# A change to a kernel

A Trainium2 kernel in Tile. Each change is traced through the code before it is run; then its result is given, and at the end why.

## The inputs

From the reference program:

~~~python
D_MODEL = 1024
BATCH = 1
SEQ = 256
DEPTH = 1
N_MEM = 256
ATTN_HEADS = 8
HEAD_DIM = 64
D_ATTN = ATTN_HEADS * HEAD_DIM
D_CONV = D_MODEL - D_ATTN
CONV_WIDTH = 31
Q_BLOCK = 128
MEM_HEADS = 4
MEM_HEAD_DIM = D_MODEL // MEM_HEADS
N_GROUPS = 4
EXPERTS_PER_GROUP = 8
N_EXPERTS = N_GROUPS * EXPERTS_PER_GROUP
TOP_K_IN_GROUP = 2
D_EXPERT = D_MODEL // 2
EPS = 1e-6
OFF_Q = 0
OFF_K = OFF_Q + D_ATTN
OFF_V = OFF_K + D_ATTN
OFF_F = OFF_V + D_ATTN
OFF_C = OFF_F + ATTN_HEADS
D_IN = OFF_C + 2 * D_CONV
kernel_name = "hybrid_fox_conformer_hmoe_block"
_drawn_inputs = setup_inputs
def setup_inputs(seed: int = 0) -> dict:
    key = jax.random.key(seed)
    ks = iter(jax.random.split(key, 32))
    f32 = jnp.float32
    def nrm(shape, fan_in):
        return jax.random.normal(next(ks), shape, f32) * (fan_in ** -0.5)
    def gain(shape):
        return 1.0 + 0.02 * jax.random.normal(next(ks), shape, f32)
    def small(shape):
        return 0.01 * jax.random.normal(next(ks), shape, f32)
    L = DEPTH
    return {
        "x": jax.random.normal(next(ks), (BATCH, SEQ, D_MODEL), f32),
        "mem": jax.random.normal(next(ks), (BATCH, N_MEM, D_MODEL), f32),
        "norm_mix_g": gain((L, D_MODEL)),
        "w_in": nrm((L, D_MODEL, D_IN), D_MODEL),
        "b_forget": jax.random.uniform(next(ks), (L, ATTN_HEADS), f32, 1.0, 6.0),
        "b_glu": small((L, 2 * D_CONV)),
        "w_dw": nrm((L, CONV_WIDTH, D_CONV), CONV_WIDTH),
        "b_dw": small((L, D_CONV)),
        "conv_ln_g": gain((L, D_CONV)),
        "conv_ln_b": small((L, D_CONV)),
        "attn_out_g": gain((L, D_ATTN)),
        "w_out": nrm((L, D_ATTN + D_CONV, D_MODEL), D_ATTN + D_CONV),
        "norm_mem_g": gain((L, D_MODEL)),
        "mem_norm_g": gain((L, D_MODEL)),
        "w_mq": nrm((L, D_MODEL, D_MODEL), D_MODEL),
        "w_mkv": nrm((L, D_MODEL, 2 * D_MODEL), D_MODEL),
        "w_mo": nrm((L, D_MODEL, D_MODEL), D_MODEL),
        "norm_ffn_g": gain((L, D_MODEL)),
        "w_route_group": nrm((L, D_MODEL, N_GROUPS), D_MODEL),
        "b_route_group": small((L, N_GROUPS)),
        "w_route_expert": nrm((L, N_GROUPS, D_MODEL, EXPERTS_PER_GROUP), D_MODEL),
        "b_route_expert": small((L, N_GROUPS, EXPERTS_PER_GROUP)),
        "w_gate": nrm((L, N_EXPERTS, D_MODEL, D_EXPERT), D_MODEL),
        "w_up": nrm((L, N_EXPERTS, D_MODEL, D_EXPERT), D_MODEL),
        "w_down": nrm((L, N_EXPERTS, D_EXPERT, D_MODEL), D_EXPERT),
        "final_g": gain((D_MODEL,)),
    }
def setup_inputs(seed=0):
    import zlib
    import numpy as np
    out = dict(_drawn_inputs(seed))
    spreads = {}
    factors = {'b_glu': 3.1,
     'b_dw': 3.665,
     'conv_ln_b': 4.497,
     'norm_mem_g': 4.624,
     'mem_norm_g': 5.375,
     'b_route_group': 25.176,
     'b_route_expert': 55.86,
     'final_g': 7.86,
     'norm_ffn_g': 8.0}
    for name, (base, spread) in spreads.items():
        noise = np.random.default_rng([zlib.crc32(name.encode()), seed]).standard_normal(out[name].shape)
        drawn = base * np.exp(spread * noise) if base else spread * noise
        out[name] = __import__('jax').numpy.asarray(drawn.astype(out[name].dtype))
    for name, factor in factors.items():
        out[name] = (out[name] * factor).astype(out[name].dtype)
    return out
~~~

## The kernel

This version passes the check below. Parts that the changes do not touch are left out, as marked.

~~~python
import math
from collections import deque
from contextlib import ExitStack
import concourse.bass as bass
import concourse.tile as tile
from concourse import mybir
from concourse.bass import ds
from concourse.masks import make_identity
F32 = mybir.dt.float32
F32R = mybir.dt.float32r
BF16 = mybir.dt.bfloat16
I32 = mybir.dt.int32
U32 = mybir.dt.uint32
AF = mybir.ActivationFunctionType
OP = mybir.AluOpType
AX = mybir.AxisListType
PSUM = bass.MemoryType.PSUM
P = 128
D = 1024
S = 256
NT = S // P
NJ = D // P
HEADS = 8
DA = 512
DC = 512
CW = 31
MH = 4
NG = 4
EPG = 8
NE = 32
DE = 512
EPS = 1e-6
CAP = 32
NITEM = 2 * S // CAP
NEG = -1.0e30
OFF_K = DA
OFF_V = 2 * DA
OFF_C = 3 * DA + HEADS
VF = 260
SLOT = 8 * VF
NTAP = 12
NPIECE = 6
AHEAD = 80
AHEAD_ATT = 150
NSLOT0 = 9
NSLOT1 = 4
NSLOT2 = 5
NSLOT3 = 4
NWARM = 7
class Ring:
    def __init__(self, tc):
        self.tc = tc
        self.nc = tc.nc
        self.size = {}
        self.first = 0
        self.todo = deque()
        self.free = deque()
        self.live = []
    def grow(self, stack, name, n, floats=2048):
        pool = stack.enter_context(self.tc.tile_pool(name=name, bufs=n, reuse_waits="tile"))
        self.size[pool] = floats
        self.free.extend([pool] * n)
        self.pump(self.first)
    def spare(self):
        pool = self.free.popleft()
        return pool.tile([P, self.size[pool]], F32, tag="w", name="spare")
    def queue(self, key, shape, src):
        self.todo.append((key, shape, src))
    def pump(self, limit=1000):
        while self.todo and self.free and limit:
            limit -= 1
            key, shape, src = self.todo.popleft()
            pool = self.free.popleft()
            n = math.prod(shape)
            assert n <= self.size[pool]
            t = pool.tile([P, self.size[pool]], F32, tag="w", name="w")
            v = t[:, :n]
            if len(shape) == 2:
                v = v.rearrange("p (a b) -> p a b", a=shape[0])
            self.nc.sync.dma_start(v, src)
            self.live.append((key, v, pool))
    def take(self, key):
        for e in self.live:
            if e[0] == key:
                self.live.remove(e)
                return e[1], e[2]
        raise KeyError(key)
    def done(self, pool):
        self.free.append(pool)
        self.pump()
def down_cols(g):
    return [(0, 512), (512, 512)] if g < NE // 4 - 1 else [(0, 512), (512, 256), (768, 256)]
def body(tc, a, out):
    nc = tc.nc
    V, A, G, T = nc.vector, nc.scalar, nc.gpsimd, nc.tensor
# ... lines 96 to 106 left out
    const = top.enter_context(tc.tile_pool(name="const", bufs=1))
    pre_ps = ExitStack()
    ps = pre_ps.enter_context(tc.tile_pool(name="ps", bufs=1, space=PSUM))
    pre = ExitStack()
    prec = pre.enter_context(tc.tile_pool(name="prec", bufs=1, side="right"))
    keep = top.enter_context(tc.tile_pool(name="keep", bufs=1))
    def mm_ps(name, shape=(P, 512)):
        return ps.tile(list(shape), F32, tag="mm", name=name, bufs=4)
    def sc_ps(name, shape=(P, 512)):
        return ps.tile(list(shape), F32, tag="sc", name=name, bufs=2)
    def tr_ps(name, shape=(P, 512)):
        return ps.tile(list(shape), F32, tag="tr", name=name, bufs=2)
    A.preload_act_table_set("natural_log_exp_and_others")
    X = const.tile([P, NT, D], F32, name="X")
    xv = x.rearrange("(i p) d -> p i d", p=P)
    gvec = {}
    def gain(nm, lay, key):
        t = (const if key == "norm_ffn_g" else prec).tile([P, NJ], F32, name="g_" + key)
        nc.sync.dma_start(t, a[nm][0].rearrange(lay, k=NJ))
        gvec[key] = t
    nc.sync.dma_start(X[:, 0], xv[:, 0])
    nc.sync.dma_start(X[:, 1], xv[:, 1])
    gain("norm_mix_g", "(p k) -> p k", "norm_mix_g")
    ident = const.tile([P, P], F32, name="ident")
    make_identity(nc, ident)
    eps_t = const.tile([P, 1], F32, name="eps_t")
    V.memset(eps_t, EPS)
    ones = const.tile([P, P], F32, name="ones")
    V.memset(ones, 1.0)
    onesd = prec.tile([P, P], F32, name="onesd")
    V.memset(onesd, 1.0 / DC)
    U = const.tile([P, P], F32, name="U")
    G.affine_select(out=U, in_=ones, pattern=[[1, P]], compare_op=OP.is_ge, fill=0.0,
                    base=0, channel_multiplier=-1)
    Ub = const.tile([P, P], BF16, name="Ub")
    G.tensor_copy(Ub, U)
    onesb = const.tile([P, P], BF16, name="onesb")
    G.memset(onesb, 1.0)
    cmask = prec.tile([P, 2 * P], F32, name="cmask")
    G.memset(cmask, 0.0)
    G.affine_select(out=cmask[:, P:], in_=cmask[:, P:], pattern=[[-1, P]], compare_op=OP.is_ge,
                    fill=NEG, base=0, channel_multiplier=1)
    iota32 = const.tile([P, NE], F32, name="iota32")
    G.iota(iota32, pattern=[[1, NE]], base=0, channel_multiplier=0,
           allow_small_or_imprecise_dtypes=True)
    iota1 = const.tile([P, CAP], F32, name="iota1")
    G.iota(iota1, pattern=[[1, CAP]], base=1, channel_multiplier=0,
           allow_small_or_imprecise_dtypes=True)
    WR = const.tile([P, NJ, 8 + NE], F32, name="WR")
    G.memset(WR, 0.0)
    BR = const.tile([P, 8 + NE], F32, name="BR")
    G.memset(BR, -3.0e38)
    iotag = const.tile([P, NG, EPG], F32, name="iotag")
    G.iota(iotag, pattern=[[1, NG], [0, EPG]], base=0, channel_multiplier=0,
           allow_small_or_imprecise_dtypes=True)
    bfor = prec.tile([P, HEADS], F32, name="bfor")
    pT = prec.tile([P, P], F32, name="pT")
    qTm = prec.tile([P, 20], F32, name="qTm")
    ring = Ring(tc)
    winv = w_in.rearrange("(p j) n -> p j n", j=NJ)
    wmqv = w_mq.rearrange("(k p) n -> p k n", p=P)
    wmkvv = w_mkv.rearrange("(p j) n -> p j n", j=NJ)
    woutv = w_out.rearrange("(k p) n -> p k n", p=P)
    wmov = w_mo.rearrange("(k p) n -> p k n", p=P)
    small = top.enter_context(tc.tile_pool(name="small", bufs=2))
    rings = ExitStack()
    ring.grow(rings, "ring0", NSLOT0, SLOT)
    def qcols(key, view, c0, n):
        ring.queue(key, (NJ, n), view[:, :, c0:c0 + n])
# ... lines 176 to 195 left out
    for h in range(2):
        for c in range(2):
            ring.queue(("mo", c, h), (4, 512), wmov[:, 4 * h:4 * h + 4, 512 * c:512 * c + 512])
    for g in range(NE // 4):
        for kind, w in (("eg", w_gate), ("eu", w_up)):
            for h in range(2):
                for q in range(4):
                    wv = w[4 * g + q].rearrange("(p j) f -> p j f", j=NJ)
                    ring.queue((kind, g, h, q), (4, DE), wv[:, 4 * h:4 * h + 4, :])
        for n, (c0, w) in enumerate(down_cols(g)):
            for q in range(4):
                wv = w_down[4 * g + q].rearrange("(p j) n -> p j n", j=4)
                ring.queue(("ed", g, n, q), (4, w), wv[:, :, c0:c0 + w])
    ring.pump(2)
    with tc.tile_pool(name="prm", bufs=1, side="right") as prm:
        prow = prm.tile([P, P], F32, name="prow")
        qrow = prm.tile([20, P], F32, name="qrow")
        nc.sync.dma_start(prow[0:124, :], a["w_dw"][0].rearrange("t (c p) -> (t c) p", p=P))
        nc.sync.dma_start(prow[124:128, :], a["b_dw"][0].rearrange("(c p) -> c p", p=P))
        nc.sync.dma_start(qrow[0:8, :], a["b_glu"][0].rearrange("(c p) -> c p", p=P))
        nc.sync.dma_start(qrow[8:12, :], a["conv_ln_g"][0].rearrange("(c p) -> c p", p=P))
        nc.sync.dma_start(qrow[12:16, :], a["conv_ln_b"][0].rearrange("(c p) -> c p", p=P))
        nc.sync.dma_start(qrow[16:20, :], a["attn_out_g"][0].rearrange("(c p) -> c p", p=P))
        t = tr_ps("prm_t")
        T.transpose(t[:, 0:P], prow, ident)
        T.transpose(t[:, P:P + 20], qrow, ident[0:20, 0:20])
        V.tensor_copy(pT, t[:, 0:P])
        V.tensor_copy(qTm, t[:, P:P + 20])
    b_dw = pT[:, 124:128]
    b_glu = qTm[:, 0:8]
    ln_g = qTm[:, 8:12]
    ln_b = qTm[:, 12:16]
    ao_g = qTm[:, 16:20]
    gain("mem_norm_g", "(p k) -> p k", "mem_norm_g")
    ring.pump(4)
    nc.sync.dma_start(bfor, a["b_forget"][0].partition_broadcast(P))
    gain("norm_mem_g", "(k p) -> p k", "norm_mem_g")
    gain("norm_ffn_g", "(p k) -> p k", "norm_ffn_g")
    gain("norm_ffn_g", "(k p) -> p k", "norm_ffn_g_b")
    nc.sync.dma_start(WR[:, :, 0:NG], a["w_route_group"][0].rearrange("(k p) g -> p k g", p=P))
    for g in range(NG):
        nc.sync.dma_start(WR[:, :, 8 + EPG * g:8 + EPG * (g + 1)],
# ... lines 238 to 240 left out
    ring.first = 1000
    ring.pump()
    def rsqrt(src, scale, shape, name, pool=None):
        pool = pool or small
        r = pool.tile(shape, F32, tag=name + "r", name=name + "r")
        A.activation(r, src, AF.Ln, scale=scale, bias=eps_t)
        A.activation(r, r, AF.Exp, scale=-0.5)
        v = pool.tile(shape, F32, tag=name + "v", name=name + "v")
        V.tensor_scalar(v, src, scale, EPS, op0=OP.mult, op1=OP.add)
        t = pool.tile(shape, F32, tag=name + "t", name=name + "t")
        V.tensor_mul(t, r, r)
        V.tensor_mul(t, t, v)
        V.tensor_scalar(t, t, -0.5, 1.5, op0=OP.mult, op1=OP.add)
        V.tensor_mul(r, r, t)
        return r
    def ssq(ss, src, eng):
        n = src.shape[1]
        if eng is A:
            junk = prec.tile([P, D], BF16, tag="junkA", name="junkA")
            A.activation(junk[:, :n], src, AF.Square, accum_out=ss)
        else:
            junk = prec.tile([P, D], BF16, tag="junkV", name="junkV")
            V.scalar_tensor_tensor(junk[:, :n], src, 1.0, src, op0=OP.mult, op1=OP.mult, accum_out=ss)
    def ssq_rstd(src, n, name):
        ss = small.tile([P, NT], F32, tag=name + "ss", name=name + "ss")
        for i in range(NT):
            ssq(ss[:, i:i + 1], src[:, i], V if i == 1 else A)
        return rsqrt(ss, 1.0 / n, [P, NT], name)
    memp = pre.enter_context(tc.tile_pool(name="memp", bufs=1, side="right"))
    kmT = memp.tile([P, NJ, S], F32, name="kmT")
    wsp = pre.enter_context(tc.tile_pool(name="wsp", bufs=NPIECE, side="right", reuse_waits="tile"))
    actA = pre.enter_context(tc.tile_pool(name="actA", bufs=1, side="right"))
    mid = ExitStack()
    actB = mid.enter_context(tc.tile_pool(name="actB", bufs=1, side="right"))
    vmp = mid.enter_context(tc.tile_pool(name="vmp", bufs=1, side="right"))
    vm = vmp.tile([P, NT, D], F32, name="vm")
    nsplit = [0]
    def split(v):
        m = v.shape[2]
        n = 2 * VF // m
        for k in range(0, v.shape[1], n):
            src = v[:, k:k + n]
            with tc.high_priority(AHEAD):
                hi = wsp.tile([P, 2 * VF], F32R, tag="WH", name="WH")[:, :n * m].rearrange("p (a b) -> p a b", a=n)
                lo = wsp.tile([P, 2 * VF], F32R, tag="WL", name="WL")[:, :n * m].rearrange("p (a b) -> p a b", a=n)
# ... lines 286 to 290 left out
    def mm3(o, L, R, first, last):
        T.matmul(o, L[0], R[0], start=first, stop=False)
        T.matmul(o, L[0], R[1], start=False, stop=False)
        T.matmul(o, L[1], R[0], start=False, stop=last)
    def act_pair(pool, name):
        return (pool.tile([P, NJ, S], F32R, tag="aH", name=name + "H"),
                pool.tile([P, NJ, S], F32R, tag="aL", name=name + "L"))
    def put_split(pair, j, src, g):
        A.activation(pair[0][:, j], src, AF.Copy, scale=g)
        V.scalar_tensor_tensor(pair[1][:, j], src, g, pair[0][:, j].bitcast(F32), op0=OP.mult, op1=OP.subtract)
    def transposed(pair, src, g, k0, k1, cols, name):
        for k2 in range(k0, k1, 2):
            t = tr_ps(name + "t", (P, 2, S))
            for kk in range(2):
                for i in range(NT):
                    T.transpose(t[:, kk, i * P:(i + 1) * P], src[:, i, cols(k2 + kk)], ident)
            for kk in range(2):
                put_split(pair, k2 + kk, t[:, kk], g[:, k2 + kk:k2 + kk + 1])
    def strided(j):
        return slice(j, None, NJ)
    def blocked(k):
        return slice(k * P, (k + 1) * P)
    def normed(src, dst):
        for i in range(NT):
            ss = small.tile([P, 1], F32, tag="nrmss", name="nrmss")
            ssq(ss, src[:, i], V if i == 1 else A)
            r = rsqrt(ss, 1.0 / D, [P, 1], "nrm1")
            if i == 0:
                V.tensor_scalar(dst[:, i], src[:, i], r, None, op0=OP.mult)
            else:
                A.activation(dst[:, i], src[:, i], AF.Copy, scale=r)
    def wstat(key, pair, name):
        w, pool = ring.take(key)
        o = [mm_ps(name, (P, S)) for _ in range(2)]
        for j, W in enumerate(split(w)):
            for b in range(2):
                bs = slice(b * P, (b + 1) * P)
                mm3(o[b], (W[0][:, bs], W[1][:, bs]), (pair[0][:, j], pair[1][:, j]), j == 0, j == NJ - 1)
        ring.done(pool)
        return o
    def astat(key, pair, n, name, outs=None, first=True, last=True, j0=0):
        w, pool = ring.take(key)
        if outs is None:
            outs = [mm_ps(name) for _ in range(NT)]
        nj = w.shape[1]
        for jj, W in enumerate(split(w)):
            for i in range(NT):
                ts_ = slice(i * P, (i + 1) * P)
                mm3(outs[i][:, :n], (pair[0][:, j0 + jj, ts_], pair[1][:, j0 + jj, ts_]), W,
                    first and jj == 0, last and jj == nj - 1)
        ring.done(pool)
        return outs
    attn = ExitStack()
    atp = attn.enter_context(tc.tile_pool(name="atp", bufs=1, side="right"))
    cvp = attn.enter_context(tc.tile_pool(name="cvp", bufs=1, side="right"))
    sel = atp.tile([P, HEADS, P], F32, name="sel")
    G.memset(sel, 0.0)
    for o_ in (0, 64):
        G.affine_select(out=sel, in_=sel, pattern=[[-1, HEADS], [0, P]], compare_op=OP.not_equal, fill=1.0,
                        base=-o_, channel_multiplier=1)
    cpad = atp.tile([P, NT, P], F32, name="cpad")
    G.memset(cpad, 0.0)
    normed(X, vm)
    hT = act_pair(actA, "h")
    transposed(hT, vm, gvec["norm_mix_g"], 0, NJ, strided, "h")
    mraw, mpool = ring.take(("mem", 0))
    normed(mraw, mraw)
    mT = act_pair(actB, "m")
    z = cvp.tile([P, 4, S + CW - 1], F32, name="z")
    V.memset(z[:, :, 0:CW - 1], 0.0)
    y = cvp.tile([P, 4, S], F32, name="y")
    def conv_taps(cb):
        acc = sc_ps("cacc", (P, S))
        V.tensor_scalar(acc, z[:, cb, 0:S], pT[:, cb:cb + 1], b_dw[:, cb:cb + 1], op0=OP.mult, op1=OP.add)
        for t in range(1, CW):
            dst = acc if t < CW - 1 else y[:, cb]
            V.scalar_tensor_tensor(dst, z[:, cb, t:t + S], pT[:, 4 * t + cb:4 * t + cb + 1], acc,
                                   op0=OP.mult, op1=OP.add)
            yield
    def all_taps():
        for cb in range(4):
            yield from conv_taps(cb)
    taps = all_taps()
    def some_taps(n):
        for _ in range(n):
            next(taps, None)
    def conv_chunk(c):
        pa = wstat(("ca", c), hT, "pa")
        pg = wstat(("cg", c), hT, "pg")
        for b in range(2):
            cb = 2 * c + b
            sg = cvp.tile([P, S], F32, tag="sg", name="sg", bufs=2)
            A.activation(sg, pg[b], AF.Sigmoid, bias=b_glu[:, 4 + cb:5 + cb])
            V.scalar_tensor_tensor(z[:, cb, CW - 1:], pa[b], b_glu[:, cb:cb + 1], sg, op0=OP.add, op1=OP.mult)
# ... lines 385 to 389 left out
    qT = atp.tile([P, 4, S], F32, name="qT")
    kT = atp.tile([P, 4, S], F32, name="kT")
    vS = atp.tile([P, NT, DA], F32, name="vS")
    fS = atp.tile([P, NT, HEADS], F32, name="fS")
# ... lines 394 to 411 left out
    ab = atp.tile([P, NT, HEADS], F32, name="ab")
    V.tensor_scalar(ab, fS, -1.0, None, op0=OP.mult)
    V.tensor_tensor(ab, ab, fS, op=OP.min)
    A.activation(ab, ab, AF.Exp)
    A.activation(ab, ab, AF.Ln, bias=1.0)
    lf = atp.tile([P, NT, HEADS], F32, name="lf")
    V.scalar_tensor_tensor(lf, fS, 0.0, ab, op0=OP.min, op1=OP.subtract)
    cps = tr_ps("cps")
    T.matmul(cps[:, 0:8], U, lf[:, 0], start=True, stop=True)
    T.matmul(cps[:, 8:16], ones, lf[:, 0], start=True, stop=False)
    T.matmul(cps[:, 8:16], U, lf[:, 1], start=False, stop=True)
    cS = atp.tile([P, NT, HEADS], F32, name="cS")
    V.tensor_copy(cS.rearrange("p i h -> p (i h)"), cps[:, 0:16])
    for o_ in (0, 64):
        V.tensor_scalar(cpad[:, :, o_:o_ + HEADS], cS, -1.0, None, op0=OP.mult)
    nct = tr_ps("nct")
    for i in range(NT):
        T.transpose(nct[:, i * P:(i + 1) * P], cpad[:, i], ident)
    ncT = atp.tile([P, S], F32, name="ncT")
    V.tensor_copy(ncT, nct[:, 0:S])
    att = atp.tile([P, NT, DA], F32, name="att")
    att_sum = [small.tile([P, HEADS], F32, tag="rs%d" % i, name="rs", bufs=1) for i in range(NT)]
    def att_scores(i, hq):
        nk = (i + 1) * P
        sp = [sc_ps("sp", (P, 2, S)) for _ in range(2)]
        for k in range(2):
            hp = 2 * hq + k
            for hh in range(2):
                r = slice(64 * hh, 64 * hh + 64)
                T.matmul(sp[hh][:, k, :nk], qT[r, hp, i * P:(i + 1) * P], kT[r, hp, 0:nk], start=True, stop=False)
            for hh in range(2):
                r = slice(64 * hh, 64 * hh + 64)
                T.matmul(sp[hh][:, k, :nk], sel[r, 2 * hp + hh], ncT[r, 0:nk], start=False, stop=True)
        res = []
        for hh in range(2):
            sb = atp.tile([P, 2, S], F32, tag="sb", name="sb", bufs=4)
            for k in range(2):
                h = 2 * (2 * hq + k) + hh
                V.scalar_tensor_tensor(sb[:, k, :nk], sp[hh][:, k, :nk], cS[:, i, h:h + 1],
                                       cmask[:, 2 * P - nk:], op0=OP.add, op1=OP.add)
            nm = small.tile([P, 2], F32, tag="nm", name="nm")
            V.tensor_reduce(nm, sb[:, :, :nk], AX.X, OP.max, negate=True)
            for k in range(2):
                h = 2 * (2 * hq + k) + hh
                A.activation(sb[:, k, :nk], sb[:, k, :nk], AF.Exp, bias=nm[:, k:k + 1],
                             accum_out=att_sum[i][:, h:h + 1])
            res.append(sb)
        return res
    po = {}
    def att_values(i, hq, sbs):
# ... lines 462 to 464 left out
        for hh in range(2):
# ... lines 466 to 469 left out
            pt = atp.tile([P, 2, 2, P], F32, tag="pt", name="pt", bufs=2)
# ... lines 471 to 476 left out
        if hq == 1:
            rr = small.tile([P, HEADS], F32, tag="rr", name="rr")
# ... lines 479 to 498 left out
    V.tensor_tensor(y, y, mu.unsqueeze(1).to_broadcast([P, 4, S]), op=OP.subtract)
# ... lines 500 to 505 left out
    V.tensor_tensor(y, y, lr.unsqueeze(1).to_broadcast([P, 4, S]), op=OP.mult)
# ... lines 507 to 514 left out
    def mem_values(c):
        os_ = astat(("mv", c, 0), mT, 512, "pmv", last=False)
        astat(("mv", c, 1), mT, 512, "pmv", outs=os_, first=False, j0=4)
        for i in range(NT):
            A.copy(vm[:, i, 512 * c:512 * c + 512], os_[i])
# ... lines 520 to 533 left out
    cr = mid.enter_context(tc.tile_pool(name="cr", bufs=2, side="right", reuse_waits="tile"))
    rm = ssq_rstd(X, D, "nrm")
    rsc = small.tile([P, NT], F32, name="rsc")
    V.tensor_scalar(rsc, rm, 1.0 / math.sqrt(D // MH), None, op0=OP.mult)
    oT = act_pair(actA, "oT")
    def cross_scores(h):
        o = wstat(("mq", h), h2, "pmq")
        qm = cr.tile([P, 2, S], F32, tag="qm", name="qm")
        for b in range(2):
            A.copy(qm[:, b], o[b])
        sp = sc_ps("csp", (P, NT, S))
# ... lines 545 to 547 left out
        nm = small.tile([P, NT], F32, tag="cnm", name="cnm")
        V.tensor_reduce(nm, sp, AX.X, OP.max, negate=True)
        V.tensor_mul(nm, nm, rsc)
        pr = cr.tile([P, NT, S], F32, tag="pr", name="pr")
        rs = small.tile([P, NT], F32, tag="crs", name="crs")
# ... lines 553 to 559 left out
    def cross_values(h, pr):
# ... lines 561 to 564 left out
        pt = cr.tile([P, NT, S], F32, tag="cpt", name="cpt")
# ... lines 566 to 584 left out
    ss2 = small.tile([P, NT, 2], F32, name="ss2")
# ... lines 586 to 599 left out
    def rtile(n, name, dt=F32):
        return keep.tile([P, NT, n], dt, name=name)
    lp = [sc_ps("lp") for _ in range(NT)]
    for k in range(NJ):
        for i in range(NT):
            T.matmul(lp[i][:, 0:8 + NE], tT[:, k, i * P:(i + 1) * P], WR[:, k], start=k == 0, stop=k == NJ - 1)
    ss = small.tile([P, NT], F32, name="ss")
    V.tensor_add(ss, ss2[:, :, 0], ss2[:, :, 1])
    r2 = rsqrt(ss, 1.0 / D, [P, NT], "r2", keep)
    lg = rtile(8 + NE, "lg")
    for i in range(NT):
        V.scalar_tensor_tensor(lg[:, i], lp[i][:, 0:8 + NE], r2[:, i:i + 1], BR, op0=OP.mult, op1=OP.add)
    lgb = keep.tile([P, 8 + NE], BF16, name="lgb")
    A.copy(lgb, lg[:, 1])
    def keep_warm(n):
        t = sc_ps("warm", (8 + NE, 512))
        for _ in range(n):
            T.matmul(t, lgb, onesb.unsqueeze(1).to_broadcast([P, 4, P]), start=True, stop=True)
    key = keep.tile([P, NT, NE], F32, name="key")
    GT = keep.tile([P, NT, NE], F32, name="GT")
    gm, gi = rtile(8, "gm"), rtile(8, "gi", U32)
    for i in range(NT):
        V.max(gm[:, i], lg[:, i, 0:8])
        V.max_index(gi[:, i], gm[:, i], lg[:, i, 0:8])
    gidx = rtile(1, "gidx")
    V.tensor_copy(gidx, gi[:, :, 0:1])
    el = rtile(NE, "el")
    for i in range(NT):
        V.tensor_scalar(el[:, i], iotag.rearrange("p g e -> p (g e)"), gidx[:, i], NEG, op0=OP.not_equal, op1=OP.mult)
    V.tensor_add(el, el, lg[:, :, 8:])
    em, ei = rtile(8, "em"), rtile(8, "ei", U32)
    for i in range(NT):
        V.max(em[:, i], el[:, i])
        V.max_index(ei[:, i], em[:, i], el[:, i])
    ids = rtile(2, "ids")
    V.tensor_copy(ids, ei[:, :, 0:2])
    M = rtile(NE, "M", BF16)
    for i in range(NT):
        V.tensor_scalar(M[:, i], iota32, ids[:, i, 0:1], None, op0=OP.is_equal)
        V.scalar_tensor_tensor(M[:, i], iota32, ids[:, i, 1:2], M[:, i], op0=OP.is_equal, op1=OP.add)
    keep_warm(NWARM)
    pp = sc_ps("pp")
    T.matmul(pp[:, 0:NE], Ub, M[:, 0], start=True, stop=True)
    T.matmul(pp[:, NE:2 * NE], onesb, M[:, 0], start=True, stop=False)
    T.matmul(pp[:, NE:2 * NE], Ub, M[:, 1], start=False, stop=True)
    V.tensor_tensor(key.rearrange("p i e -> p (i e)"), pp[:, 0:2 * NE], M.rearrange("p i e -> p (i e)"), op=OP.mult)
    pre.close()
    pre_ps.close()
    mo = top.enter_context(tc.tile_pool(name="moe", bufs=1, side="right", reuse_waits="tile"))
    ring.grow(rings, "ring3", NSLOT3)
    ps2 = top.enter_context(tc.tile_pool(name="ps2", bufs=4, space=PSUM, reuse_waits="tile"))
    psY = top.enter_context(tc.tile_pool(name="psY", bufs=1, space=PSUM, reuse_waits="tile"))
    gff = gvec["norm_ffn_g"]
    def e_ps(name, shape=(P, 512)):
        return ps2.tile(list(shape), F32, tag="e", name=name)
    Yp = [[psY.tile([P, 512], F32, name="Y%d%d" % (i, n)) for n in range(2)] for i in range(NT)]
    def pick_mats(key_v, n, eng):
        w = n // CAP
        Sv = mo.tile([P, NT, n], F32, tag="S", name="S")
        SR = mo.tile([P, NT, n], F32, tag="SR", name="SR")
        V.tensor_tensor(Sv.rearrange("p i (q c) -> p (i q) c", c=CAP),
                        iota1.unsqueeze(1).to_broadcast([P, NT * w, CAP]),
                        key_v.unsqueeze(2).to_broadcast([P, NT * w, CAP]), op=OP.is_equal)
        A.activation(SR[:, 0], Sv[:, 0], AF.Copy, scale=r2[:, 0:1])
        eng.tensor_scalar(SR[:, 1], Sv[:, 1], r2[:, 1:2], None, op0=OP.mult)
        return Sv, SR
    def gate_mats(Sv, g_v, n):
        w = n // CAP
        GS = mo.tile([P, NT, n], F32, tag="GS", name="GS")
        V.tensor_tensor(GS.rearrange("p i (q c) -> p (i q) c", c=CAP),
                        Sv.rearrange("p i (q c) -> p (i q) c", c=CAP),
                        g_v.unsqueeze(2).to_broadcast([P, NT * w, CAP]), op=OP.mult)
        return GS
    def gather(SR, n):
        tg = mo.tile([P, NJ, n], F32, tag="tg", name="tg", bufs=2)
        for jb in range(2):
            t = e_ps("tgp", (P, 4, n))
            for j in range(4):
                for i in range(NT):
                    T.matmul(t[:, j], X[:, i, 4 * jb + j::NJ], SR[:, i], start=i == 0, stop=i == NT - 1)
            V.tensor_tensor(tg[:, 4 * jb:4 * jb + 4], t,
                            gff[:, 4 * jb:4 * jb + 4].unsqueeze(2).to_broadcast([P, 4, n]), op=OP.mult)
        return tg
    def put_back(GS, n):
        t = e_ps("GSp", (P, NT, P))
        for i in range(NT):
            T.transpose(t[0:n, i], GS[:, i], ident)
        GST = mo.tile([n, NT, P], F32, tag="GST", name="GST", bufs=2)
        V.tensor_copy(GST, t[0:n])
        return GST
    def hidden_T(pg, pu, n):
        sg = mo.tile([n, DE], F32, tag="sgm", name="sgm")
        A.activation(sg, pg[0:n], AF.Silu)
        V.tensor_mul(sg, sg, pu[0:n])
        t = e_ps("hTp", (P, 4, n))
        for j in range(4):
            T.transpose(t[:, j], sg[:, j::4], ident[0:n, 0:n])
        hTt = mo.tile([P, 4, n], F32, tag="hT", name="hT", bufs=2)
        A.copy(hTt, t)
        return hTt
    def combine(pd, n, GST, outs, w, first=False, last=False):
        yd = mo.tile([n, 512], F32, tag="yd", name="yd", bufs=2)
        ins = A.copy(yd[:, :w], pd[0:n, :w])
        for i in range(NT):
            T.matmul(outs[i], GST[:, i], yd[:, :w], start=first, stop=last)
        return ins
    def Ycols(c0, w):
        return [Yp[i][c0 // 512][:, c0 % 512:c0 % 512 + w] for i in range(NT)]
    def compact(v, g, tag):
        t = mo.tile([P, NT, 4], F32, tag=tag, name=tag)
        V.tensor_copy(t, v[:, :, 4 * g:4 * g + 4])
        return t.rearrange("p i q -> p (i q)")
    def start_group(g):
        Sv, SR = pick_mats(compact(key, g, "kc"), P, G)
        GS = gate_mats(Sv, compact(GT, g, "gc"), P)
        return gather(SR, P), put_back(GS, P)
    def overflow_table():
        pn = e_ps("pn")
        for i in range(NT):
            T.matmul(pn[:, 0:NE], onesb, M[:, i], start=i == 0, stop=i == NT - 1)
        nE = keep.tile([P, NE], F32, name="nE")
        V.tensor_copy(nE, pn[:, 0:NE])
        nb_ = keep.tile([P, NE], F32, name="nb_")
        V.tensor_scalar(nb_, nE, float(CAP), None, op0=OP.is_gt)
        for b in range(2, S // CAP):
            V.scalar_tensor_tensor(nb_, nE, float(CAP * b), nb_, op0=OP.is_gt, op1=OP.add)
        en = keep.tile([P, NE], F32, name="en")
        V.tensor_tensor_scan(en, ones[:, 0:NE], nb_, 0.0, op0=OP.mult, op1=OP.add)
        ntot = keep.tile([P, 1], I32, name="ntot")
        V.tensor_copy(ntot, en[:, NE - 1:NE])
        thr = keep.tile([P, NITEM], F32, name="thr")
        eidx = keep.tile([P, NITEM], I32, name="eidx")
        cmp_ = mo.tile([P, NITEM, NE], F32, tag="sgm", name="cmp_")
        it = iota32[:, 0:NITEM]
        enb = en.unsqueeze(1).to_broadcast([P, NITEM, NE])
        V.tensor_tensor(cmp_, enb, it.unsqueeze(2).to_broadcast([P, NITEM, NE]), op=OP.is_le)
        ef = keep.tile([P, NITEM], F32, name="ef")
        V.tensor_reduce(ef, cmp_, AX.X, OP.add)
        V.tensor_scalar(ef, ef, float(NE - 1), None, op0=OP.min)
        V.tensor_copy(eidx, ef)
        V.tensor_tensor(cmp_, cmp_, enb, op=OP.mult)
        V.tensor_reduce(ef, cmp_, AX.X, OP.max)
        V.tensor_sub(thr, it, ef)
        V.tensor_scalar(thr, thr, 1.0, float(CAP), op0=OP.add, op1=OP.mult)
        return ntot, eidx, thr
    def overflow(ntot, eidx, thr):
        ow = [ring.spare() for _ in range(2)]
        nv = nc.values_load(ntot[0:1, 0:1], min_val=0, max_val=NITEM)
        with tc.If(nv > 0):
            with tc.For_i(0, nv, 1) as it_:
                er = nc.values_load(eidx[0:1, ds(it_, 1)], min_val=0, max_val=NE - 1)
                kv = mo.tile([P, NT], F32, tag="kc", name="okv")
                gv = mo.tile([P, NT], F32, tag="gc", name="ogv")
                V.tensor_copy(kv.unsqueeze(2), key[:, :, ds(er, 1)])
                V.tensor_copy(gv.unsqueeze(2), GT[:, :, ds(er, 1)])
                V.tensor_tensor(kv, kv, thr[:, ds(it_, 1)].to_broadcast([P, NT]), op=OP.subtract)
                Sv, SR = pick_mats(kv, CAP, G)
                tg = gather(SR, CAP)
                GST = put_back(gate_mats(Sv, gv, CAP), CAP)
                pgu = []
                for w in (w_gate, w_up):
                    o = e_ps("oo")
                    for h in range(2):
                        wt_ = ow[h][:, :2048].rearrange("p (j f) -> p j f", j=4)
                        nc.sync.dma_start(wt_, w[ds(er, 1)].rearrange("o (p j) f -> p (o j) f", j=NJ)[:, 4 * h:4 * h + 4])
                        for jj in range(4):
                            j = 4 * h + jj
                            T.matmul(o[0:CAP], tg[:, j], wt_[:, jj], start=j == 0, stop=j == NJ - 1,
                                     tile_position=(0, 0))
                    pgu.append(o)
                hh = hidden_T(pgu[0], pgu[1], CAP)
                for n in range(2):
                    o = e_ps("od")
                    wt_ = ow[n][:, :2048].rearrange("p (j f) -> p j f", j=4)
                    nc.sync.dma_start(wt_, w_down[ds(er, 1)].rearrange("o (p j) n -> p (o j) n", j=4)[
                        :, :, 512 * n:512 * n + 512])
                    for j in range(4):
                        T.matmul(o[0:CAP], hh[:, j], wt_[:, j], start=j == 0, stop=j == 3, tile_position=(0, 0))
                    combine(o, CAP, GST, Ycols(512 * n, 512), 512)
    fin = {}
    slices = [(0, 512), (512, 256), (768, 256)]
    def out_slice(s, outs, base):
        c0, w = slices[s]
        cs = slice(c0, c0 + w)
        for i in range(NT):
            V.tensor_add(fin["Z"][:, i, cs], outs[i], base[:, i, cs])
            junk = mo.tile([P, 512], F32, tag="sgm", name="fjunk")
            A.activation(junk[:, :w], fin["Z"][:, i, cs], AF.Square, accum_out=fin["ss"][:, i, s:s + 1])
            V.tensor_mul(fin["Z"][:, i, cs], fin["Z"][:, i, cs], fg[:, cs])
    SR0 = pick_mats(compact(key, 0, "kc"), P, V)
    tg0 = gather(SR0[1], P)
# ... lines 791 to 799 left out
    gtop = rtile(1, "gtop")
    V.reciprocal(gtop, gsum)
    den, wt = rtile(1, "den"), rtile(2, "wt")
    V.tensor_scalar(den, dl, 1.0, None, op0=OP.add)
    V.reciprocal(den, den)
    V.tensor_mul(wt[:, :, 0:1], gtop, den)
    V.tensor_mul(wt[:, :, 1:2], wt[:, :, 0:1], dl)
    G2 = rtile(NE, "G2")
    for i in range(NT):
        V.tensor_scalar(GT[:, i], iota32, ids[:, i, 0:1], wt[:, i, 0:1], op0=OP.is_equal, op1=OP.mult)
        V.tensor_scalar(G2[:, i], iota32, ids[:, i, 1:2], wt[:, i, 1:2], op0=OP.is_equal, op1=OP.mult)
    V.tensor_add(GT, GT, G2)
    state = (tg0, put_back(gate_mats(SR0[0], compact(GT, 0, "gc"), P), P))
    NGR = NE // 4
    table = None
    for g in range(NGR):
        tg, GST = state
        pgu = []
        for kind in ("eg", "eu"):
            o = e_ps(kind)
            for h in range(2):
                ws = [ring.take((kind, g, h, q)) for q in range(4)]
                for jj in range(4):
                    j = 4 * h + jj
                    for q in range(4):
                        T.matmul(o[32 * q:32 * q + 32], tg[:, j, 32 * q:32 * q + 32], ws[q][0][:, jj],
                                 start=j == 0, stop=j == NJ - 1, tile_position=(0, 32 * q))
                for q in range(4):
                    ring.done(ws[q][1])
            pgu.append(o)
        hh = hidden_T(pgu[0], pgu[1], P)
# ... lines 831 to 833 left out
        if last:
# ... lines 835 to 837 left out
            fin["ss"] = keep.tile([P, NT, 3], F32, name="fss")
# ... lines 839 to 864 left out
    Z = fin["Z"]
    ov_ = out[0].rearrange("(i p) d -> p i d", p=P)
    rr = []
    for i in range(NT):
        r = keep.tile([P, 1], F32, name="fr%d" % i)
        V.tensor_reduce(r, fin["ss"][:, i], AX.X, OP.add)
        A.activation(r, r, AF.Sqrt, scale=1.0 / D, bias=eps_t)
# ... lines 872 to 883 left out
NAMES = ["x", "mem", "norm_mix_g", "w_in", "b_forget", "b_glu", "w_dw", "b_dw", "conv_ln_g", "conv_ln_b",
# ... lines 885 to 887 left out
def kernel(**inputs):
# ... lines 889 to 894 left out
    for name in NAMES:
        v = _np.ascontiguousarray(inputs[name])
        arrays["in_" + name] = v
        aps[name] = nc.dram_tensor("in_" + name, v.shape, mybir.dt.from_np(v.dtype), kind="ExternalInput").ap()
    o = nc.dram_tensor("out_0_dram", (1, S, D), F32, kind="ExternalOutput").ap()
# ... lines 900 to 904 left out
~~~

## The check

Each version is built for the chip and then run in the instruction-level simulator with its race detector on. The run must end, and the outputs must be finite and agree with the reference within bounds. A version can fail by a data race, a semaphore race, a deadlock, NaN or inf, wrong values, a read of memory that it has not written, or a refusal by the build. The simulator fills memory that was never written with NaN and refuses most reads of bytes that still belong to an earlier tile. Tile gives a tile its slot at its first write; tiles of one tag take their slots in the order in which the code first writes them, while other ready work may be reordered; a deadlock over slots is found when the kernel is built.

## Change 1, to the kernel above

~~~diff
--- before.py
+++ after.py
@@ -45,8 +45,9 @@
 NSLOT0 = 9
 NSLOT1 = 4
 NSLOT2 = 5
-NSLOT3 = 4
+NSLOT3 = 5
 NWARM = 7
+NWARM0 = 16
 class Ring:
     def __init__(self, tc):
         self.tc = tc
@@ -116,7 +117,7 @@
         return ps.tile(list(shape), F32, tag="sc", name=name, bufs=2)
     def tr_ps(name, shape=(P, 512)):
         return ps.tile(list(shape), F32, tag="tr", name=name, bufs=2)
-    A.preload_act_table_set("natural_log_exp_and_others")
+    A.preload_act_table(AF.Sqrt)
     X = const.tile([P, NT, D], F32, name="X")
     xv = x.rearrange("(i p) d -> p i d", p=P)
     gvec = {}
@@ -131,32 +132,33 @@
     make_identity(nc, ident)
     eps_t = const.tile([P, 1], F32, name="eps_t")
     V.memset(eps_t, EPS)
-    ones = const.tile([P, P], F32, name="ones")
+    ones = prec.tile([P, P], F32, name="ones")
     V.memset(ones, 1.0)
     onesd = prec.tile([P, P], F32, name="onesd")
     V.memset(onesd, 1.0 / DC)
-    U = const.tile([P, P], F32, name="U")
+    U = prec.tile([P, P], F32, name="U")
     G.affine_select(out=U, in_=ones, pattern=[[1, P]], compare_op=OP.is_ge, fill=0.0,
                     base=0, channel_multiplier=-1)
     Ub = const.tile([P, P], BF16, name="Ub")
     G.tensor_copy(Ub, U)
     onesb = const.tile([P, P], BF16, name="onesb")
     G.memset(onesb, 1.0)
-    cmask = prec.tile([P, 2 * P], F32, name="cmask")
-    G.memset(cmask, 0.0)
-    G.affine_select(out=cmask[:, P:], in_=cmask[:, P:], pattern=[[-1, P]], compare_op=OP.is_ge,
-                    fill=NEG, base=0, channel_multiplier=1)
+    def keep_warm(lhs, n):
+        t = sc_ps("warm")
+        for _ in range(n):
+            T.matmul(t[0:lhs.shape[1]], lhs, onesb.unsqueeze(1).to_broadcast([P, 4, P]), start=True, stop=True)
+    keep_warm(onesb, NWARM0)
     iota32 = const.tile([P, NE], F32, name="iota32")
     G.iota(iota32, pattern=[[1, NE]], base=0, channel_multiplier=0,
            allow_small_or_imprecise_dtypes=True)
     iota1 = const.tile([P, CAP], F32, name="iota1")
     G.iota(iota1, pattern=[[1, CAP]], base=1, channel_multiplier=0,
            allow_small_or_imprecise_dtypes=True)
-    WR = const.tile([P, NJ, 8 + NE], F32, name="WR")
+    WR = prec.tile([P, NJ, 8 + NE], F32, name="WR")
     G.memset(WR, 0.0)
-    BR = const.tile([P, 8 + NE], F32, name="BR")
+    BR = prec.tile([P, 8 + NE], F32, name="BR")
     G.memset(BR, -3.0e38)
-    iotag = const.tile([P, NG, EPG], F32, name="iotag")
+    iotag = prec.tile([P, NG, EPG], F32, name="iotag")
     G.iota(iotag, pattern=[[1, NG], [0, EPG]], base=0, channel_multiplier=0,
            allow_small_or_imprecise_dtypes=True)
     bfor = prec.tile([P, HEADS], F32, name="bfor")
@@ -207,20 +209,14 @@
                 wv = w_down[4 * g + q].rearrange("(p j) n -> p j n", j=4)
                 ring.queue(("ed", g, n, q), (4, w), wv[:, :, c0:c0 + w])
     ring.pump(2)
-    with tc.tile_pool(name="prm", bufs=1, side="right") as prm:
-        prow = prm.tile([P, P], F32, name="prow")
-        qrow = prm.tile([20, P], F32, name="qrow")
-        nc.sync.dma_start(prow[0:124, :], a["w_dw"][0].rearrange("t (c p) -> (t c) p", p=P))
-        nc.sync.dma_start(prow[124:128, :], a["b_dw"][0].rearrange("(c p) -> c p", p=P))
-        nc.sync.dma_start(qrow[0:8, :], a["b_glu"][0].rearrange("(c p) -> c p", p=P))
-        nc.sync.dma_start(qrow[8:12, :], a["conv_ln_g"][0].rearrange("(c p) -> c p", p=P))
-        nc.sync.dma_start(qrow[12:16, :], a["conv_ln_b"][0].rearrange("(c p) -> c p", p=P))
-        nc.sync.dma_start(qrow[16:20, :], a["attn_out_g"][0].rearrange("(c p) -> c p", p=P))
-        t = tr_ps("prm_t")
-        T.transpose(t[:, 0:P], prow, ident)
-        T.transpose(t[:, P:P + 20], qrow, ident[0:20, 0:20])
-        V.tensor_copy(pT, t[:, 0:P])
-        V.tensor_copy(qTm, t[:, P:P + 20])
+    prow = prec.tile([P, P], F32, name="prow")
+    qrow = prec.tile([20, P], F32, name="qrow")
+    nc.sync.dma_start(prow[0:124, :], a["w_dw"][0].rearrange("t (c p) -> (t c) p", p=P))
+    nc.sync.dma_start(prow[124:128, :], a["b_dw"][0].rearrange("(c p) -> c p", p=P))
+    nc.sync.dma_start(qrow[0:8, :], a["b_glu"][0].rearrange("(c p) -> c p", p=P))
+    nc.sync.dma_start(qrow[8:12, :], a["conv_ln_g"][0].rearrange("(c p) -> c p", p=P))
+    nc.sync.dma_start(qrow[12:16, :], a["conv_ln_b"][0].rearrange("(c p) -> c p", p=P))
+    nc.sync.dma_start(qrow[16:20, :], a["attn_out_g"][0].rearrange("(c p) -> c p", p=P))
     b_dw = pT[:, 124:128]
     b_glu = qTm[:, 0:8]
     ln_g = qTm[:, 8:12]
@@ -313,12 +309,11 @@
     def normed(src, dst):
         for i in range(NT):
             ss = small.tile([P, 1], F32, tag="nrmss", name="nrmss")
-            ssq(ss, src[:, i], V if i == 1 else A)
-            r = rsqrt(ss, 1.0 / D, [P, 1], "nrm1")
-            if i == 0:
-                V.tensor_scalar(dst[:, i], src[:, i], r, None, op0=OP.mult)
-            else:
-                A.activation(dst[:, i], src[:, i], AF.Copy, scale=r)
+            ssq(ss, src[:, i], A)
+            A.activation(ss, ss, AF.Sqrt, scale=1.0 / D, bias=eps_t)
+            r = small.tile([P, 1], F32, tag="nrmr1", name="nrmr1")
+            V.reciprocal(r, ss)
+            V.tensor_scalar(dst[:, i], src[:, i], r, None, op0=OP.mult)
     def wstat(key, pair, name):
         w, pool = ring.take(key)
         o = [mm_ps(name, (P, S)) for _ in range(2)]
@@ -341,18 +336,17 @@
         ring.done(pool)
         return outs
     attn = ExitStack()
+    dram = attn.enter_context(tc.tile_pool(name="dram", bufs=1, space=bass.MemoryType.DRAM))
     atp = attn.enter_context(tc.tile_pool(name="atp", bufs=1, side="right"))
     cvp = attn.enter_context(tc.tile_pool(name="cvp", bufs=1, side="right"))
-    sel = atp.tile([P, HEADS, P], F32, name="sel")
-    G.memset(sel, 0.0)
-    for o_ in (0, 64):
-        G.affine_select(out=sel, in_=sel, pattern=[[-1, HEADS], [0, P]], compare_op=OP.not_equal, fill=1.0,
-                        base=-o_, channel_multiplier=1)
-    cpad = atp.tile([P, NT, P], F32, name="cpad")
-    G.memset(cpad, 0.0)
     normed(X, vm)
     hT = act_pair(actA, "h")
     transposed(hT, vm, gvec["norm_mix_g"], 0, NJ, strided, "h")
+    t = tr_ps("prm_t")
+    T.transpose(t[:, 0:P], prow, ident)
+    T.transpose(t[:, P:P + 20], qrow, ident[0:20, 0:20])
+    V.tensor_copy(pT, t[:, 0:P])
+    V.tensor_copy(qTm, t[:, P:P + 20])
     mraw, mpool = ring.take(("mem", 0))
     normed(mraw, mraw)
     mT = act_pair(actB, "m")
@@ -422,13 +416,18 @@
     T.matmul(cps[:, 8:16], U, lf[:, 1], start=False, stop=True)
     cS = atp.tile([P, NT, HEADS], F32, name="cS")
     V.tensor_copy(cS.rearrange("p i h -> p (i h)"), cps[:, 0:16])
-    for o_ in (0, 64):
-        V.tensor_scalar(cpad[:, :, o_:o_ + HEADS], cS, -1.0, None, op0=OP.mult)
     nct = tr_ps("nct")
-    for i in range(NT):
-        T.transpose(nct[:, i * P:(i + 1) * P], cpad[:, i], ident)
-    ncT = atp.tile([P, S], F32, name="ncT")
-    V.tensor_copy(ncT, nct[:, 0:S])
+    T.transpose(nct[0:NT * HEADS, 0:P], cS.rearrange("p i h -> p (i h)"), ident)
+    ncT = atp.tile([NT * HEADS, P], F32, name="ncT")
+    A.activation(ncT, nct[0:NT * HEADS, 0:P], AF.Copy, scale=-1.0)
+    cdram = dram.tile([NT, HEADS, P], F32, name="cdram")
+    nc.scalar.dma_start(cdram.rearrange("i h p -> (i h) p"), ncT)
+    ncb = atp.tile([P, HEADS, 3, P], F32, name="ncb")
+    for i in range(NT):
+        nc.scalar.dma_start(ncb[:, :, 1 + i], cdram[i].partition_broadcast(P))
+    for b in (2, 0):
+        G.affine_select(out=ncb[:, :, b], in_=ncb[:, :, max(b, 1)], pattern=[[0, HEADS], [-1, P]],
+                        compare_op=OP.is_ge, fill=NEG, base=0, channel_multiplier=1)
     att = atp.tile([P, NT, DA], F32, name="att")
     att_sum = [small.tile([P, HEADS], F32, tag="rs%d" % i, name="rs", bufs=1) for i in range(NT)]
     def att_scores(i, hq):
@@ -438,17 +437,14 @@
             hp = 2 * hq + k
             for hh in range(2):
                 r = slice(64 * hh, 64 * hh + 64)
-                T.matmul(sp[hh][:, k, :nk], qT[r, hp, i * P:(i + 1) * P], kT[r, hp, 0:nk], start=True, stop=False)
-            for hh in range(2):
-                r = slice(64 * hh, 64 * hh + 64)
-                T.matmul(sp[hh][:, k, :nk], sel[r, 2 * hp + hh], ncT[r, 0:nk], start=False, stop=True)
+                T.matmul(sp[hh][:, k, :nk], qT[r, hp, i * P:(i + 1) * P], kT[r, hp, 0:nk], start=True, stop=True)
         res = []
         for hh in range(2):
             sb = atp.tile([P, 2, S], F32, tag="sb", name="sb", bufs=4)
             for k in range(2):
                 h = 2 * (2 * hq + k) + hh
                 V.scalar_tensor_tensor(sb[:, k, :nk], sp[hh][:, k, :nk], cS[:, i, h:h + 1],
-                                       cmask[:, 2 * P - nk:], op0=OP.add, op1=OP.add)
+                                       ncb[:, h, i:2 * i + 1].rearrange("p b k -> p (b k)"), op0=OP.add, op1=OP.add)
             nm = small.tile([P, 2], F32, tag="nm", name="nm")
             V.tensor_reduce(nm, sb[:, :, :nk], AX.X, OP.max, negate=True)
             for k in range(2):
@@ -611,10 +607,6 @@
         V.scalar_tensor_tensor(lg[:, i], lp[i][:, 0:8 + NE], r2[:, i:i + 1], BR, op0=OP.mult, op1=OP.add)
     lgb = keep.tile([P, 8 + NE], BF16, name="lgb")
     A.copy(lgb, lg[:, 1])
-    def keep_warm(n):
-        t = sc_ps("warm", (8 + NE, 512))
-        for _ in range(n):
-            T.matmul(t, lgb, onesb.unsqueeze(1).to_broadcast([P, 4, P]), start=True, stop=True)
     key = keep.tile([P, NT, NE], F32, name="key")
     GT = keep.tile([P, NT, NE], F32, name="GT")
     gm, gi = rtile(8, "gm"), rtile(8, "gi", U32)
@@ -637,7 +629,7 @@
     for i in range(NT):
         V.tensor_scalar(M[:, i], iota32, ids[:, i, 0:1], None, op0=OP.is_equal)
         V.scalar_tensor_tensor(M[:, i], iota32, ids[:, i, 1:2], M[:, i], op0=OP.is_equal, op1=OP.add)
-    keep_warm(NWARM)
+    keep_warm(lgb, NWARM)
     pp = sc_ps("pp")
     T.matmul(pp[:, 0:NE], Ub, M[:, 0], start=True, stop=True)
     T.matmul(pp[:, NE:2 * NE], onesb, M[:, 0], start=True, stop=False)
@@ -671,7 +663,7 @@
                         g_v.unsqueeze(2).to_broadcast([P, NT * w, CAP]), op=OP.mult)
         return GS
     def gather(SR, n):
-        tg = mo.tile([P, NJ, n], F32, tag="tg", name="tg", bufs=2)
+        tg = mo.tile([P, NJ, n], F32, tag="tg", name="tg")
         for jb in range(2):
             t = e_ps("tgp", (P, 4, n))
             for j in range(4):
@@ -680,11 +672,12 @@
             V.tensor_tensor(tg[:, 4 * jb:4 * jb + 4], t,
                             gff[:, 4 * jb:4 * jb + 4].unsqueeze(2).to_broadcast([P, 4, n]), op=OP.mult)
         return tg
-    def put_back(GS, n):
+    def put_back(GS, n, GST=None):
         t = e_ps("GSp", (P, NT, P))
         for i in range(NT):
             T.transpose(t[0:n, i], GS[:, i], ident)
-        GST = mo.tile([n, NT, P], F32, tag="GST", name="GST", bufs=2)
+        if GST is None:
+            GST = mo.tile([n, NT, P], F32, tag="GST", name="GST")
         V.tensor_copy(GST, t[0:n])
         return GST
     def hidden_T(pg, pu, n):
@@ -712,7 +705,7 @@
     def start_group(g):
         Sv, SR = pick_mats(compact(key, g, "kc"), P, G)
         GS = gate_mats(Sv, compact(GT, g, "gc"), P)
-        return gather(SR, P), put_back(GS, P)
+        return gather(SR, P), GS
     def overflow_table():
         pn = e_ps("pn")
         for i in range(NT):
@@ -724,7 +717,7 @@
         for b in range(2, S // CAP):
             V.scalar_tensor_tensor(nb_, nE, float(CAP * b), nb_, op0=OP.is_gt, op1=OP.add)
         en = keep.tile([P, NE], F32, name="en")
-        V.tensor_tensor_scan(en, ones[:, 0:NE], nb_, 0.0, op0=OP.mult, op1=OP.add)
+        V.tensor_tensor_scan(en, onesb[:, 0:NE], nb_, 0.0, op0=OP.mult, op1=OP.add)
         ntot = keep.tile([P, 1], I32, name="ntot")
         V.tensor_copy(ntot, en[:, NE - 1:NE])
         thr = keep.tile([P, NITEM], F32, name="thr")
@@ -743,7 +736,7 @@
         V.tensor_scalar(thr, thr, 1.0, float(CAP), op0=OP.add, op1=OP.mult)
         return ntot, eidx, thr
     def overflow(ntot, eidx, thr):
-        ow = [ring.spare() for _ in range(2)]
+        ow = [ring.spare() for _ in range(3)]
         nv = nc.values_load(ntot[0:1, 0:1], min_val=0, max_val=NITEM)
         with tc.If(nv > 0):
             with tc.For_i(0, nv, 1) as it_:
@@ -755,7 +748,7 @@
                 V.tensor_tensor(kv, kv, thr[:, ds(it_, 1)].to_broadcast([P, NT]), op=OP.subtract)
                 Sv, SR = pick_mats(kv, CAP, G)
                 tg = gather(SR, CAP)
-                GST = put_back(gate_mats(Sv, gv, CAP), CAP)
+                GST = put_back(gate_mats(Sv, gv, CAP), CAP, ow[2][0:CAP, 0:NT * P].rearrange("p (i t) -> p i t", i=NT))
                 pgu = []
                 for w in (w_gate, w_up):
                     o = e_ps("oo")
@@ -809,11 +802,12 @@
         V.tensor_scalar(GT[:, i], iota32, ids[:, i, 0:1], wt[:, i, 0:1], op0=OP.is_equal, op1=OP.mult)
         V.tensor_scalar(G2[:, i], iota32, ids[:, i, 1:2], wt[:, i, 1:2], op0=OP.is_equal, op1=OP.mult)
     V.tensor_add(GT, GT, G2)
-    state = (tg0, put_back(gate_mats(SR0[0], compact(GT, 0, "gc"), P), P))
+    state = (tg0, gate_mats(SR0[0], compact(GT, 0, "gc"), P))
     NGR = NE // 4
     table = None
     for g in range(NGR):
-        tg, GST = state
+        tg, GS = state
+        GST = put_back(GS, P)
         pgu = []
         for kind in ("eg", "eu"):
             o = e_ps(kind)
~~~

### Trace

1. The hunks, in order.
 - Constants: `NSLOT3` goes from 4 to 5, one more 8192-byte slot in `ring3`. `NWARM0 = 16` is new.
 - `A.preload_act_table(AF.Sqrt)` replaces the set by name.
 - `ones`, `U`, `WR`, `BR` and `iotag` move from `const` to `prec`. `cmask` goes.
 - `keep_warm(lhs, n)` is defined early, tag `sc`, and is called with `onesb, 16`.
 - `prow` and `qrow` live in `prec`; their transposes move after `transposed(hT, ...)`.
 - `normed` uses Sqrt and reciprocal, with new tag `nrmr1`.
 - A DRAM pool is added. `sel` and `cpad` go; `cdram` and `ncb` arrive.
 - `att_scores` loses its second matmul and reads `ncb`.
 - `tg` and `GST` drop to one buffer. `put_back` moves to the start of each group, and the overflow writes `ow[2]`.
 - `en` is scanned with `onesb`.

2. Early `keep_warm`. `G.memset(onesb, 1.0)` stands before the call. `lhs.shape[1]` is 128, so the output is `t[0:128]`, 512 fp32 or 2048 bytes, exactly one bank. The moving operand is `[P, 4, P]`, 512 columns. All 16 matmuls use `start=True, stop=True` on one tile, on one engine. The later call gives `lgb`, 40 columns, so `t[0:40]`, as the old shape had it. `sc` has two slots, and the warm tile has no reader that could hold one.

3. Moved constants: does anything read them after `pre.close()`? `U` is read by `G.tensor_copy(Ub, U)` and `cps`. `ones` is read by the `affine_select` that fills `U`, by `cps` and formerly by the scan, which now says `onesb[:, 0:NE]`, in `const`. `WR` is read in the `lp` loop, `BR` in the `lg` loop and `iotag` in the `el` loop. All three loops precede `pre.close()`. Lines 791 to 799 are left out; they are not judged. The scan takes bf16 ones and fp32 `nb_`; VectorE computes in fp32, 1.0 is exact in bf16, and the output `en` stays fp32.

4. Parameter transposes. `prow` rows 0:124 and 124:128 cover all 128; `qrow` rows 0:8, 8:12, 12:16 and 16:20 cover 20. Who reads `pT` or `qTm` before the new copies? `b_dw`, `b_glu` and the rest are only views. The first data reads are in `conv_taps` and `conv_chunk`, a generator and a function defined below the copies. `gvec` has its own tiles. The `t` at body level shadows nothing that the inner functions use, since each assigns its own `t`. No early read exists.

5. `normed`. For i = 0: `ssq` on ScalarE writes `ss`, Sqrt gives sqrt(ss/D + eps) in place, the reciprocal gives the rstd, and VectorE scales the row. For i = 1 the same with the second slot of both tags. The call `normed(mraw, mraw)` scales in place, element for element, after its sum has been taken. The Newton step is gone: is that enough error to matter? The Trainium skill measures Sqrt at up to 58 ULP on fp32 in [1,2), a few parts in a million, and it is common to a whole row. Router decisions near a tie could feel it, but only at that size.

6. The forget bias. `cS` flattened is `[128, 16]`, its transpose `[16, 128]` with row 8i+h. ScalarE copies it with scale -1.0 into `ncT`, legally from PSUM. The store writes `cdram` `(i h) p`, so `cdram[i]` is `[8, 128]`. Load i=0 fills `ncb[:, :, 1]`, load i=1 fills `ncb[:, :, 2]`. Block 0 is written by the select alone.
 Does the load race with the store, both on the scalar queue? Queue order would not be enough: the skill's DMA page says that a dependent DMA needs the first one's completion semaphore. `cdram` is a tile of a DRAM pool, so the read after write is tracked and gets that wait.

7. The selects. b = 2: input `max(2,1)=2`, in place, keeps where p - k >= 0. b = 0: input block 1, still unmasked, output block 0. Each waits on its load. Both read and write the same partitions, so no GpSimd core depends on another core's partitions. All three blocks are written before use.
 The slice `i:2*i+1` is `0:1` for i=0 (masked first block, 128 columns = nk) and `1:3` for i=1 (unmasked block 1, masked block 2, 256 columns = nk). The merge `p b k -> p (b k)` has adjacent steps. The score is qk + c_query - c_key, and masked places get about -1e30, which Exp turns to 0. Every row keeps its diagonal, so no row has an empty sum.

8. `att_scores` matmuls. `sp[hh][:, k, :nk]` now has `start=True, stop=True`. The start for k=1 clears bits over the bank of k=0, but k=0 receives no further accumulation and its data stay. The two row halves go to `sp[0]` and `sp[1]`, different banks. The old waits on `sel` and `ncT` leave with the matmul; VectorE now waits for `ncb`.

9. One-buffer `tg`. `tg0` is written before the loop. In group g the eg and eu loops read `tg[:, j, ...]`. Lines 831 to 833, between `hidden_T` and the `last` test, are left out; from the printed loop `state` is consumed at its top, so any `start_group` for g+1 stands either after those reads or on hidden lines. A write placed after the reads waits for matmuls already issued, which is no cycle.

10. One-buffer `GST` and `GS`. At g=0 `put_back` reads GS(0) and fills GST. At g=3 the copy into GST waits for group 2's combines, which stand earlier in code. At g=7 GST is still needed by the last combine. Would the overflow then wait on GST for ever if it ran before that combine? It does not touch the tag: `ow[2][0:CAP, 0:NT * P]` is 32 by 256 floats of a 2048-float slot, written by `V.tensor_copy(GST, t[0:n])` before `combine` reads it. Its own GS needs GS(7) released, and GS(7) was read at the top of group 7.

11. Is a third spare available? After `ring.first = 1000` and the full `ring.pump()`, `free` is non-empty only once `todo` is empty. If the grows use all counts, slots are 9+4+5+5 = 23. Group 7 needs 16 + 12 = 28 loads, so 5 remain queued; eg frees 8, leaving 3 free, and eu raises that to 11. The supply grew by one with the demand. The call itself is left out.

12. Space. MoE phase: +8192 for the slot; minus 512+512+1280+160+128 = 2592 from `const`, 4096 from `tg`, 1024 from `GST`. Net +480, less a little from the dropped `nrm1` tags. Attention phase: `ncb` 8·3·128·4 = 12288, against `sel` 4096, `cpad` 1024 and 512 of `ncT`: +6656. `prow` plus `qrow` add 1024 and `cmask` removes 1024. The full totals need the unseen `ring.grow` calls and tiles, so they cannot be formed. This is the open risk.

13. Weighing. No printed line gives a certain fault. The riskiest new access is the broadcast read of `cdram`, closed by its being a tile with a tracked write from `ncT`, with the block arithmetic closed by `i:2*i+1`. What remains is a refusal for space in the attention phase or over the preload call, then the accuracy of Sqrt. The forecast is a pass.

Verdict before the run: it passes the check (chance of passing: 77 in 100).

### Result

The version passed the check.

## Why change 1 passed

A near version deadlocked:

~~~text
DeadlockException: Deadlock detected!
Tile GST_4521 (needed by I-4458, BassTileConditionalBlock from kernel.py::740) is waiting for a slot of tag 'GST' (without tag= or offset=, a tile's tag is its name) of pool 'moe' (bufs=1); all of that tag's slots are held by GST_4354.
If the tiles on a line above must be live at the same time, raise bufs= for their tag or give some of them another tag.
  line 893, in kernel: with _tile.TileContext(nc) as tc:
~~~

From that version to this one:

~~~diff
--- before.py
+++ after.py
@@ -673,9 +673,10 @@
                             gff[:, 4 * jb:4 * jb + 4].unsqueeze(2).to_broadcast([P, 4, n]), op=OP.mult)
         return tg
-    def put_back(GS, n):
+    def put_back(GS, n, GST=None):
         t = e_ps("GSp", (P, NT, P))
         for i in range(NT):
             T.transpose(t[0:n, i], GS[:, i], ident)
-        GST = mo.tile([n, NT, P], F32, tag="GST", name="GST")
+        if GST is None:
+            GST = mo.tile([n, NT, P], F32, tag="GST", name="GST")
         V.tensor_copy(GST, t[0:n])
         return GST
@@ -736,5 +737,5 @@
         return ntot, eidx, thr
     def overflow(ntot, eidx, thr):
-        ow = [ring.spare() for _ in range(2)]
+        ow = [ring.spare() for _ in range(3)]
         nv = nc.values_load(ntot[0:1, 0:1], min_val=0, max_val=NITEM)
         with tc.If(nv > 0):
@@ -748,5 +749,5 @@
                 Sv, SR = pick_mats(kv, CAP, G)
                 tg = gather(SR, CAP)
-                GST = put_back(gate_mats(Sv, gv, CAP), CAP)
+                GST = put_back(gate_mats(Sv, gv, CAP), CAP, ow[2][0:CAP, 0:NT * P].rearrange("p (i t) -> p i t", i=NT))
                 pgu = []
                 for w in (w_gate, w_up):
~~~

The easiest place to break was the cut of tag `GST` from `bufs=2` to one slot. In the last group `GST = put_back(GS, P)` holds that slot until the group's last `combine`, and the overflow's conditional block needs its own matrix.

The near version took it from the same tag. Its message says that `GST_4521`, needed by the `BassTileConditionalBlock`, waits while `GST_4354` holds the only slot. Likely `GST_4354` is group 7's matrix, with a combine placed behind the block; those lines are left out. The block is scheduled as one unit, so it cannot start, and the slot is not released while it waits. The kernel before the change had a second slot.

This version passes `ow[2][0:CAP, 0:NT * P]` into `put_back`, so `if GST is None:` skips the allocation. The view takes 256 floats per partition of a third `ring.spare()`, which has at least 2048 if it comes from `ring0` or `ring3`, and `V.tensor_copy(GST, t[0:n])` fills it before `combine` reads it. The rule comes from the message: a tile that needs a slot of a full tag waits for the holder's release, and here that never comes.

The overflow's `tg` and `GS` also use single slots, but group 7's copies were read by its matmuls and by the `put_back` at its top.

On a chip. No chip run of this version is shown, and a pass in the simulator leaves that open.

The trace in hindsight. The forecast was right. Step 10 decided it: it asked whether the overflow would wait on GST for ever and closed that with `ow[2]`, the line the near version lacks. The recount agrees: 2592 bytes leave `const`, the MoE phase gains 480 and the attention phase 6656, each less a little from the dropped `nrm1` tags, and 28 loads face 23 slots. Steps 9, 10 and 11 rested partly on left-out lines: where `start_group`, the last `combine` and the overflow stand. Step 11 also guessed that the grows use every count. Step 10 called the spare a 2048-float slot, but a `ring0` slot has 2080 floats and the printed code does not fix which pool is popped; the view fits in either. The pass settles the open space sum, the preload call and, for the check's inputs, the accuracy of Sqrt. Step 9 did not mention that the overflow's `gather` takes the single `tg` slot too.

To carry over. When a tag is cut to one buffer, list every allocation of it, those inside a conditional block included, and check that no tile of the tag still has a reader behind that block. If one has, see that the block gets its storage elsewhere.
